# A change to a kernel

A Trainium2 kernel in Tile. Each change is traced through the code before it is run; then its result is given, and at the end why.

## The inputs

From the reference program:

~~~python
D_MODEL = 1024
BATCH = 1
SEQ = 512
DEPTH = 2
GRID_W = 64
CTX_LEN = 256
HEAD_DIM = 64
NA_HEADS = 8
NA_WIDTH = NA_HEADS * HEAD_DIM
WIN_R = 8
WIN_C = 16
GQA_Q_HEADS = 8
GQA_KV_HEADS = 2
GQA_GROUP = GQA_Q_HEADS // GQA_KV_HEADS
GQA_WIDTH = GQA_Q_HEADS * HEAD_DIM
GQA_KV_WIDTH = GQA_KV_HEADS * HEAD_DIM
Q_BLOCK = 128
ROPE_THETA = 10000.0
ROT_AXIS = HEAD_DIM // 2
EPS = 1e-6
SPLIT_SIZES = (NA_WIDTH, NA_WIDTH, GQA_KV_WIDTH, GQA_KV_WIDTH,
               NA_WIDTH, GQA_WIDTH, NA_WIDTH, GQA_WIDTH, D_MODEL, D_MODEL)
KV_COLS = 2 * NA_WIDTH + 2 * GQA_KV_WIDTH
IN_COLS = sum(SPLIT_SIZES)
NORM_EPS = 1e-6
CONV_K = 4
ATTN_HEADS = 8
ATTN_HEAD_DIM = 64
ATTN_WIDTH = ATTN_HEADS * ATTN_HEAD_DIM
DILATED_PATTERNS = ((128, 1), (512, 4), (2048, 16))
ATTN_BLOCK = 128
LRU_WIDTH = D_MODEL // 2
LRU_BLOCKS = 8
LRU_C = 8.0
AB_IN = 3 * ATTN_WIDTH + 2 * LRU_WIDTH
DN_HEADS = 8
DN_HEAD_DIM = 128
DN_WIDTH = DN_HEADS * DN_HEAD_DIM
DN_CHUNK = 64
XA_HEADS = 4
N_MEM = 256
def setup_inputs(seed=0):
    out = dict(first_inputs(seed))
    for name, value in second_inputs(seed + 1).items():
        if name != "x":
            out[name + "_2"] = value
    return out
def setup_inputs(seed=0):
    import zlib
    import numpy as np
    out = dict(_drawn_inputs(seed))
    spreads = {}
    factors = {'norm_g': 2.904,
     'q_norm_a': 8.0,
     'k_norm_a': 8.0,
     'q_norm_b': 8.0,
     'k_norm_b': 8.0,
     'rpb': 8.0,
     'ffn1_norm_2': 4.397,
     'mix_norm_2': 2.752,
     'xa_norm_2': 8.0,
     'xa_mem_norm_2': 8.0,
     'ffn2_norm_2': 5.421,
     'lru_b_a_2': 8.0,
     'lru_b_x_2': 8.0,
     'dn_o_norm_2': 5.628,
     'final_norm_2': 2.786}
    for name, (base, spread) in spreads.items():
        noise = np.random.default_rng([zlib.crc32(name.encode()), seed]).standard_normal(out[name].shape)
        drawn = base * np.exp(spread * noise) if base else spread * noise
        out[name] = __import__('jax').numpy.asarray(drawn.astype(out[name].dtype))
    for name, factor in factors.items():
        out[name] = (out[name] * factor).astype(out[name].dtype)
    return out
~~~

## The kernel

This version passes the check below. Parts that the changes do not touch are left out, as marked.

~~~python
from contextlib import ExitStack
from itertools import islice
import concourse.bass as bass
import concourse.tile as tile
from concourse import mybir
from concourse._compat import with_exitstack
F32 = mybir.dt.float32
F32R = mybir.dt.float32r
I32 = mybir.dt.int32
AF = mybir.ActivationFunctionType
OP = mybir.AluOpType
AX = mybir.AxisListType
P = 128
D = 1024
NCH = 8
S = 512
# ... lines 17 to 29 left out
for _n, _w in (("ident", 128), ("perm", 128), ("triu", 128), ("incl", 128),
# ... lines 31 to 42 left out
for _n, _w in (("c", 8), ("c_ctx", 8), ("norm_g", 16), ("b_ada", 48), ("xa_mem_norm_2", 16),
               ("ffn1_norm_2", 16), ("mix_norm_2", 16), ("xa_norm_2", 16), ("ffn2_norm_2", 16),
               ("final_norm_2", 8), ("lru_conv_w_2", 16), ("lru_conv_b_2", 4), ("lru_b_a_2", 4),
               ("lru_b_x_2", 4), ("lru_lambda_2", 4), ("dn_o_norm_2", 1), ("dn_conv_w_2", 96)):
# ... lines 47 to 49 left out
class Net:
    def __init__(self, ctx, tc, I):
        self.ctx, self.tc, self.nc, self.I = ctx, tc, tc.nc, I
        self.cp = ctx.enter_context(tc.tile_pool(name="cp", bufs=1))
        self.sm = ctx.enter_context(tc.tile_pool(name="sm", bufs=3))
        self.wst = ctx.enter_context(tc.tile_pool(name="wst", bufs=3))
        self.whi = ctx.enter_context(tc.tile_pool(name="whi", bufs=4))
        self.wlo = ctx.enter_context(tc.tile_pool(name="wlo", bufs=4))
        self.dp = ctx.enter_context(tc.tile_pool(name="dp", bufs=1, space=bass.MemoryType.DRAM))
        self.pp = ctx.enter_context(tc.tile_pool(name="pp", bufs=1, space=bass.MemoryType.PSUM))
        self.nps = self.nprod = 0
    def psum(self, tag="ps"):
        if tag is None:
            tag = ("p3", "pS", "p3", "pT", "p3", "pS", "p1", "po")[self.nps % 8]
            self.nps += 1
        elif tag == "ps":
            tag = ("p3", "p3", "p3", "p1")[self.nprod % 4]
            self.nprod += 1
        return self.pp.tile([P, 512], F32, name=tag, tag=tag, bufs=dict(p3=3, p1=1, pS=2, pT=1, po=1)[tag])
    def dram(self, shape, name):
        return self.dp.tile(shape, F32, name=name, tag=name)
    def setup(self):
        nc, I = self.nc, self.I
# ... lines 73 to 76 left out
        self.ident = self.c["ident"]
# ... lines 78 to 82 left out
        self.col = {n: cols[:, a:b] for n, (a, b) in _COL.items()}
# ... lines 84 to 92 left out
        s = self.wst.tile([P, 1024], F32, name="ws", tag="ws")[:, :n]
        self.nc.sync.dma_start(s, src)
        h = self.whi.tile([P, 1024], F32R, name="wh", tag="wh")[:, :n]
# ... lines 96 to 106 left out
    def rsqrt(self, src, n, mul, add, bufs=3):
# ... lines 108 to 121 left out
    def rows(self, r, ts, out):
        ps = self.psum()
        n = len(ts)
        for i, t in enumerate(ts):
            self.nc.tensor.transpose(ps[:, i * P:(i + 1) * P], r[:, t:t + 1].to_broadcast([P, P]), self.ident)
# ... lines 127 to 137 left out
def during(gen, extra):
    for i, _ in enumerate(gen):
        if extra.get(i):
            extra[i]()
        yield
def weave(gens):
    n = max(c for _, c in gens)
    left = [[g, c, 0] for g, c in gens]
# ... lines 146 to 154 left out
class Start:
    def __init__(self, net):
        self.net = net
# ... lines 158 to 163 left out
    def silu_c(self):
        net, nc = self.net, self.net.nc
        s = net.sm.tile([P, 8, 2], F32, name="silc", tag="silc", bufs=1)
        for i, n in enumerate(("c", "c_ctx")):
            nc.scalar.activation(s[:, :, i], net.col[n], AF.Silu)
# ... lines 169 to 171 left out
    def ada(self, l, pool):
        net, nc = self.net, self.net.nc
        steps = []
        st = {}
        def piece(g, q):
# ... lines 177 to 183 left out
                    nc.tensor.matmul(st["ps"][:4, :], self.sT[:, 2 * q + k, :], w[:, k, :],
                                     start=(q == 0 and k == 0 and i == 0), stop=(q == 3 and k == 1 and i == 1))
# ... lines 186 to 192 left out
            if g == 5 and q == 3:
                mod = self.mod[l]
                b = net.col["b_ada"][:, 24 * l:24 * l + 24]
                nc.vector.tensor_tensor(mod, st["mod"][:, :48].rearrange("p (a b) -> p a b", b=2),
                                        b.unsqueeze(2).to_broadcast([P, 24, 2]), op=OP.add)
                g_ = net.col["norm_g"][:, 8 * l:8 * l + 8]
# ... lines 199 to 201 left out
        for g in range(6):
            for q in range(4):
                steps.append(lambda g=g, q=q: piece(g, q))
        return steps
    def memory(self, pool):
        net, nc = self.net, self.net.nc
# ... lines 208 to 215 left out
        ps = net.psum(None)
# ... lines 217 to 223 left out
    def kv(self, l, pool):
        net, nc = self.net, self.net.nc
        steps = []
        st = {}
        def prep():
            mh = pool.tile([P, 8, L], F32R, name="mh", tag="mh", bufs=1)
            ml = pool.tile([P, 8, L], F32R, name="ml", tag="ml", bufs=1)
            g = net.col["xa_mem_norm_2"][:, 8 * l:8 * l + 8]
# ... lines 232 to 259 left out
        for j in range(8):
            steps.append(lambda j=j: kpiece(j))
        for g in range(2):
            for q in range(4):
                steps.append(lambda g=g, q=q: vpiece(g, q))
        return steps
class Block1:
    def __init__(self, net, start, ctx):
        self.net, self.start = net, start
# ... lines 269 to 282 left out
        net, nc = self.net, self.net.nc
        n = xs[0].shape[1]
        nt = n // P
        ps = net.psum()
# ... lines 287 to 293 left out
    def modulated(self, xs, l, i):
        net, nc = self.net, self.net.nc
        A, B = self.start.A[l], self.start.mod[l]
        n = xs[0].shape[1]
        out = []
        for c, x in enumerate(xs):
            nc.vector.tensor_scalar(x, x, A[:, c, i:i + 1], B[:, c, i:i + 1], op0=OP.mult, op1=OP.add)
# ... lines 301 to 303 left out
            out.append((hi, lo))
# ... lines 305 to 316 left out
        net, nc = self.net, self.net.nc
# ... lines 318 to 337 left out
    def stacked(self, src, nt, name):
        net, nc = self.net, self.net.nc
# ... lines 340 to 343 left out
        for t0 in range(0, nt, 4):
            n = min(4, nt - t0)
            ps = net.psum()
            for i in range(n):
                nc.tensor.transpose(ps[:, i * P:(i + 1) * P], hl[:, t0 + i, :].bitcast(F32), net.ident)
# ... lines 349 to 351 left out
        net, nc = self.net, self.net.nc
# ... lines 353 to 362 left out
    def weighted(self, po, p, parts, n0=0):
        net, nc = self.net, self.net.nc
        parts = sorted(parts, key=lambda a: a[0] - a[1])
        for g0 in range(0, len(parts), 4):
# ... lines 367 to 369 left out
            for i, (a, b, _) in enumerate(g):
                nc.tensor.transpose(ps[:b - a, i * P:(i + 1) * P], p[:, a:b], net.ident)
# ... lines 372 to 382 left out
            for i, (a, b, v) in enumerate(g):
                nc.tensor.matmul(po, pT[:b - a, i * P:(i + 1) * P], v,
                                 start=g0 + i == 0, stop=g0 + i == len(parts) - 1)
    def ctx_queries(self, qA, kA, kB, sums, po, vparts):
        net, nc = self.net, self.net.nc
        ps_ = []
        def first():
# ... lines 390 to 398 left out
            ps_.append(p)
        def second():
            for b in range(2):
                self.weighted(po()[:, (4 + b) * HD:(5 + b) * HD], ps_[0],
# ... lines 403 to 410 left out
    def head_out(self, po, sums, nt, o):
        net, nc = self.net, self.net.nc
# ... lines 413 to 415 left out
        nc.vector.tensor_tensor(o, po[:, :nt * HD].rearrange("p (t d) -> p t d", d=HD),
                                r.unsqueeze(2).to_broadcast([P, nt, HD]), op=OP.mult)
    def na_proj(self, l, u):
        net, nc = self.net, self.net.nc
# ... lines 420 to 447 left out
        net = self.net
# ... lines 449 to 453 left out
    def na_bias(self, base):
# ... lines 455 to 457 left out
        for j0, w, m0 in ((8, 192, 0), (0, 256, 192), (0, 192, 448)):
# ... lines 459 to 462 left out
            out.append(bias[:, :w + L])
        return out
    def na_unit(self, l, u, kn, qn, vr, vs):
        net, nc = self.net, self.net.nc
# ... lines 467 to 474 left out
    def na_head(self, l, i, nq, kn, qn, vr, vs, base, o):
        net, nc = self.net, self.net.nc
        hs = slice(i * HD, (i + 1) * HD)
        st = {}
        def po():
            if "po" not in st:
                st["po"] = net.psum("po")
            return st["po"]
# ... lines 483 to 501 left out
        def second(b):
# ... lines 503 to 510 left out
            self.weighted(po()[:, b * HD:(b + 1) * HD], p, parts)
            if b == nq - 1:
                self.head_out(po(), sums, nq, o[:, :nq, hs])
        items = [(lambda b=b: first(b), lambda b=b: second(b)) for b in range(4)]
        if l == 0:
            c = {}
            def cfirst():
                c["f"] = self.ctx_queries(st["qA"], st["kA"], st["kB"], sums, po, [vr[:, 4, hs], vr[:, 5, hs]])
                c["f"][0]()
            def csecond():
                c["f"][1]()
                self.head_out(po(), sums, nq, o[:, :nq, hs])
            items.append((cfirst, csecond))
        return items
    def gqa_tables(self, l):
        net, nc = self.net, self.net.nc
# ... lines 527 to 555 left out
        net, nc = self.net, self.net.nc
# ... lines 557 to 566 left out
        net = self.net
# ... lines 568 to 575 left out
        net, nc = self.net, self.net.nc
# ... lines 577 to 586 left out
    def gqa_head(self, l, i, nq, kA, kB, qn, vs, o):
        net, nc = self.net, self.net.nc
        hs = slice(i * HD, (i + 1) * HD)
        st = {}
        def po():
            if "po" not in st:
                st["po"] = net.psum("po")
            return st["po"]
# ... lines 595 to 612 left out
        def finish():
            nc.vector.tensor_tensor(tot[:, :4], sums[:, 0, :4], sums[:, 1, :4], op=OP.add)
            self.head_out(po(), tot, nq, o[:, :nq, hs])
        def second(b):
            self.weighted(po()[:, b * HD:(b + 1) * HD], st[b],
                          [(t * P, (t + 1) * P, vs[t]) for t in range(NT)])
            if b == nq - 1:
                finish()
        items = [(lambda b=b: first(b), lambda b=b: second(b)) for b in range(4)]
        if l == 0:
            c = {}
            def cfirst():
                c["f"] = self.ctx_queries(st["qA"], kA, kB, tot, po, vs[4:])
                c["f"][0]()
            def csecond():
                c["f"][1]()
                finish()
            items.append((cfirst, csecond))
# ... lines 631 to 634 left out
        net, nc = self.net, self.net.nc
# ... lines 636 to 643 left out
    def gated(self, l, u, n_):
        net, nc = self.net, self.net.nc
# ... lines 646 to 652 left out
        for f in range(2):
            hi = self.bp.tile([P, n_], F32R, name="ath", tag="at", bufs=8)
            lo = self.bp.tile([P, n_], F32R, name="atl", tag="at", bufs=8)
            for t0, n in ((0, 4), (4, nq - 4)):
# ... lines 657 to 659 left out
                for i in range(n):
                    nc.tensor.transpose(ps[:, i * P:(i + 1) * P], o[:, t0 + i, f * P:(f + 1) * P], net.ident)
                sl = slice(t0 * P, (t0 + n) * P)
                net.split(ps[:, :n * P], hi[:, sl], lo[:, sl])
            out.append((hi, lo))
# ... lines 665 to 667 left out
    def fm(self, w, xs, l):
        out = []
        for a, b in self.ranges(l):
            ps = self.net.psum(None)[:, :b - a]
            self.net.mm3(ps, [(wh, wl, h[:, a:b], lo[:, a:b]) for (wh, wl), (h, lo) in zip(w, xs)])
            out.append((ps, a, b))
        return out
    def fm_h(self, w, l):
        out = []
        for i, (a, b) in enumerate(self.ranges(l)):
            ps = self.net.psum(None)[:, :b - a]
            self.net.mm3(ps, [(wh, wl, h, lo) for (wh, wl), (h, lo) in zip(w, self.h[i])])
            out.append((ps, a, b))
        return out
    def chunk(self, piece, nk):
        wh, wl = piece
        return [(wh[:, k, :], wl[:, k, :]) for k in range(nk)]
    def merge(self, l, emit):
        net, nc, I = self.net, self.net.nc, self.net.I
# ... lines 687 to 689 left out
        for i, (wg, wo) in enumerate((("w_ga", "w_o_a"), ("w_gb", "w_o_b"))):
            gate = []
            for j in range(8):
# ... lines 693 to 695 left out
                gate.append(m)
            at = self.gated(l, 2 * i, n) + self.gated(l, 2 * i + 1, n)
            for j in range(8):
# ... lines 699 to 701 left out
                for po, a, b in self.fm(self.chunk(wop, 8)[(j % 2) * 4:(j % 2) * 4 + 4], at, l):
                    nc.vector.scalar_tensor_tensor(m[:, a:b], m[:, a:b], 1.0, po, op0=OP.add, op1=OP.mult)
                if i == 0:
                    first.append(m)
# ... lines 706 to 709 left out
                merged.append((hi, lo))
# ... lines 711 to 717 left out
        net, nc = self.net, self.net.nc
        with net.tc.tile_pool(name=f"att{l}", bufs=2) as self.bp:
# ... lines 720 to 738 left out
        with net.tc.tile_pool(name=f"mrg{l}", bufs=2) as self.bp:
            emit_scope(self.bp)
    def first(self, pool):
        net, nc = self.net, self.net.nc
        xT = net.I["xT"].rearrange("(c p) t -> p c t", p=P)
        self.x0 = []
        for i, (a, b) in enumerate(((0, S), (S, T))):
            xs, acc = [], pool.tile([P, S], F32, name="acc", tag="acc", bufs=1)
            for c in range(8):
# ... lines 748 to 750 left out
                xs.append(x)
            self.normed(xs, acc, pool)
            self.x0.append(xs)
    def run(self, open_xres):
        net, nc = self.net, self.net.nc
        xT = net.I["xT"].rearrange("(c p) t -> p c t", p=P)
        def middle(pool):
            gate = self.start.gate[0]
            st = {}
            def emit(c, i, ps):
# ... lines 761 to 767 left out
                st["x"].append(x)
# ... lines 769 to 787 left out
class Block2:
    def __init__(self, net, start, xres, ctx):
        self.net, self.start, self.x = net, start, xres
        self.np_ = ctx.enter_context(net.tc.tile_pool(name="norm", bufs=2))
    def norm(self, name, l):
        net, nc = self.net, self.net.nc
        g = net.col[name][:, 8 * l:8 * l + 8] if name else None
        acc = self.np_.tile([P, S], F32, name="acc", tag="acc", bufs=1)
        self.h = []
        for c in range(8):
            if name:
# ... lines 799 to 802 left out
                self.h.append((hi, lo))
# ... lines 804 to 809 left out
        ps = net.psum(None)
# ... lines 811 to 818 left out
    def fm(self, src, xs, ps=None):
        ps = self.net.psum(None) if ps is None else ps
        wh, wl = self.net.weight(src, len(xs))
# ... lines 822 to 824 left out
        net = self.net
# ... lines 826 to 833 left out
    def add(self, c, ps, scale=1.0):
        self.net.nc.vector.scalar_tensor_tensor(self.x[c], ps, scale, self.x[c], op0=OP.mult, op1=OP.add)
    def ffn(self, n, l):
        net, nc = self.net, self.net.nc
        win, wout = net.I[f"{n}_w_in"], net.I[f"{n}_w_out"]
        self.norm(f"{n}_norm_2", l)
        with net.tc.tile_pool(name=f"{n}{l}", bufs=3) as pool:
            for k0, kn in ((0, 8), (8, 8), (16, 6)):
                hid = []
                for j in range(k0, k0 + kn):
# ... lines 844 to 854 left out
                    hid.append((hi, lo))
# ... lines 856 to 876 left out
    def conv(self, ps, w, pool, bias=None):
        net, nc = self.net, self.net.nc
        xp = pool.tile([P, S + 3], F32, name="xp", tag="xp", bufs=2)
# ... lines 880 to 889 left out
    def lru(self, pool):
        net, nc, I = self.net, self.net.nc, self.net.I
        nlam = pool.tile([P, 4], F32, name="nlam", tag="nlam", bufs=1)
        nc.vector.tensor_scalar(nlam, net.col["lru_lambda_2"], -1.0, None, op0=OP.mult)
# ... lines 894 to 897 left out
        for n in "ax":
            hb[n] = pool.tile([P, 4], F32, name=f"hb{n}", tag=f"hb{n}", bufs=1)
            nc.vector.tensor_scalar(hb[n], net.col[f"lru_b_{n}_2"], 0.5, None, op0=OP.mult)
# ... lines 901 to 907 left out
        cw = net.col["lru_conv_w_2"]
        for c in range(4):
            xc = self.conv(self.fm(I["ab_fm"][8 + c], self.h), [cw[:, 4 * i + c:4 * i + c + 1] for i in range(4)],
                           pool, net.col["lru_conv_b_2"][:, c:c + 1])
# ... lines 912 to 928 left out
            hs.append(h)
        out = []
        for c in range(4):
# ... lines 932 to 936 left out
            out.append(hs[c])
        return out
    def dilated(self, pool):
        net, nc, I = self.net, self.net.nc, self.net.I
# ... lines 941 to 943 left out
        for t, ps in enumerate(self.tm(I["ab_v"])):
# ... lines 945 to 948 left out
        for j in range(4):
# ... lines 950 to 957 left out
            for i in range(2):
# ... lines 959 to 967 left out
                po = net.psum("po")
                for b in range(4):
# ... lines 970 to 978 left out
                    for t in range(b + 1):
                        nc.tensor.transpose(pt[:, t * P:(t + 1) * P], p[:, t * P:(t + 1) * P], net.ident)
                    pT = pool.tile([P, S], F32, name="dpT", tag="dpT", bufs=3)
                    (nc.vector.tensor_copy if b % 2 else nc.scalar.copy)(pT[:, :n], pt[:, :n])
                    for t in range(b + 1):
                        nc.tensor.matmul(po[:, b * HD:(b + 1) * HD], pT[:, t * P:(t + 1) * P], v[:, t, hs],
# ... lines 985 to 987 left out
                nc.vector.tensor_tensor(o[:, :, hs], po[:, :4 * HD].rearrange("p (t d) -> p t d", d=HD),
                                        r.unsqueeze(2).to_broadcast([P, 4, HD]), op=OP.mult)
        return o
    def transposed(self, o, at, scale=None):
        net, nc = self.net, self.net.nc
        ps = net.psum(None)
        for t in range(4):
            nc.tensor.transpose(ps[:, t * P:(t + 1) * P], o[:, t, at:at + P], net.ident)
# ... lines 996 to 1002 left out
    def mixer0(self):
        net = self.net
        self.norm("mix_norm_2", 0)
        with net.tc.tile_pool(name="mix0", bufs=2) as pool:
# ... lines 1007 to 1009 left out
            for y in hs:
                hi, lo = self.pair()
                net.split(y, hi, lo)
                xs.append((hi, lo))
            for c in range(8):
                self.add(c, self.fm(net.I["ab_w_out"][c], xs))
    def decays(self, pool):
        net, nc, I = self.net, self.net.nc, self.net.I
        ps = net.psum(None)
# ... lines 1019 to 1022 left out
        for t in range(4):
            nc.tensor.transpose(pt[:, t * 16:(t + 1) * 16], ab[:, t * P:(t + 1) * P], net.ident[:16, :16])
# ... lines 1025 to 1049 left out
    def proj(self, src, out):
        ps = self.net.psum("pS")
        wh, wl = self.net.weight(src, 8)
        for k in range(8):
            self.net.mm3(ps, [(wh[:, k, :], wl[:, k, :], *self.h[k])], first=k == 0, last=k == 7)
            if k < 7:
                yield
        out["ps"] = ps
    def head(self, h, hd, pool, late):
        net, nc, I = self.net, self.net.nc, self.net.I
        cw = net.col["dn_conv_w_2"]
        q4 = lambda a: a.rearrange("p (t d) -> p t d", d=P)
        bc = lambda a: a.unsqueeze(2).to_broadcast([P, 4, P])
        tl = lambda name, bufs: pool.tile([P, S], F32, name=name, tag=f"dn{name}", bufs=bufs)
        ones = net.c["ones"][:, 0:1]
        def across(ps, src):
            for t in range(4):
                nc.tensor.transpose(ps[:, t * P:(t + 1) * P], src(t), net.ident)
            return ps
        cols = lambda a: lambda t: a[:, t * P:(t + 1) * P]
        xT = {}
        def conv(n):
            j = {"q": 0, "k": 8, "v": 16}[n] + h
            yield from self.proj(I["dn_qkv"][j], hd)
            xc = self.conv(hd["ps"], [cw[:, 24 * a + j:24 * a + j + 1] for a in range(4)], pool)
            xT[n] = tl(n + "T", 3 if n != "v" else 1)
            nc.scalar.activation(xT[n], xc, AF.Silu)
            yield
        yield from during(conv("k"), {5: late})
        yield from conv("q")
        if h == 0:
            self.decays(pool)
        dc = {n: a[:, :, h] for n, a in self.dc.items()}
        ps = across(net.psum("p3"), lambda t: dc["gc"][:, t:t + 1].to_broadcast([P, P]))
        e = tl("e", 1)
        nc.vector.tensor_tensor(q4(e), q4(ps), net.c["incl"].unsqueeze(1).to_broadcast([P, 4, P]), op=OP.add)
        for t in range(4):
            nc.scalar.activation(e[:, t * P:(t + 1) * P], e[:, t * P:(t + 1) * P], AF.Exp, bias=dc["ngc"][:, t:t + 1])
        yield
        pn = net.psum("p3")
        def squares(i, n):
            sq = tl("sq", 1)
            nc.scalar.activation(sq, xT[n], AF.Square)
            for t in range(4):
                nc.tensor.matmul(pn[:, 4 * i + t:4 * i + t + 1], sq[:, t * P:(t + 1) * P], ones, start=True, stop=True)
        squares(0, "k")
        yield
        z = tl("z", 3)
        yield from during(self.proj(I["dn_z"][h], hd), {4: lambda: squares(1, "q")})
        r = pool.tile([P, 8], F32, name="dr", tag="dr", bufs=4)
        nc.vector.tensor_copy(r, net.rsqrt(pn[:, :8], 8, 1.0, 1e-6))
        rk, rq = r[:, 0:4], r[:, 4:8]
        rb = pool.tile([P, 4], F32, name="rkb", tag="rkb", bufs=4)
        nc.vector.tensor_tensor(rb, rk, dc["beta"], op=OP.mult)
        s = pool.tile([P, 4], F32, name="dns", tag="dns", bufs=3)
        nc.vector.tensor_tensor(s, rk, dc["dk"], op=OP.mult)
        w = pool.tile([P, 4], F32, name="nw", tag="nw", bufs=4)
        nc.vector.scalar_tensor_tensor(w, rb, -1.0, dc["egc"], op0=OP.mult, op1=OP.mult)
        nc.gpsimd.tensor_tensor(out=q4(e), in0=q4(e), in1=bc(rk), op=OP.mult)
        nc.vector.tensor_tensor(z, hd["ps"], self.rb, op=OP.mult)
        nc.scalar.activation(z, z, AF.Silu)
        yield
        U, A, X = tl("U", 2), tl("A", 3), tl("X", 2)
        def product(m, n):
            ps = net.psum("p3")
            for t in range(4):
                sl = slice(t * P, (t + 1) * P)
                nc.tensor.matmul(ps[:, sl], xT["k"][:, sl], xT[n][:, sl], start=True, stop=True)
            nc.vector.tensor_tensor(m, ps, e, op=OP.mult)
        def scaled():
            ps = across(net.psum("p3"), lambda t: rb[:, t:t + 1].to_broadcast([P, P]))
            nc.vector.tensor_tensor(U, U, ps, op=OP.mult)
            nc.gpsimd.tensor_tensor(out=q4(X), in0=q4(U), in1=self.lev[:, :P].unsqueeze(1).to_broadcast([P, 4, P]),
                                    op=OP.mult)
            nc.gpsimd.tensor_tensor(out=q4(X), in0=net.ident.unsqueeze(1).to_broadcast([P, 4, P]), in1=q4(X),
                                    op=OP.subtract)
        yield from during(conv("v"), {1: lambda: product(U, "k"), 2: scaled, 3: lambda: product(A, "q")})
        def late():
            vb, kd = tl("vb", 3), tl("kd", 3)
            nc.vector.tensor_tensor(q4(kd), q4(across(net.psum("p3"), cols(xT["k"]))), bc(s), op=OP.mult)
            nc.vector.tensor_tensor(q4(vb), q4(across(net.psum("p3"), cols(xT["v"]))), bc(dc["beta"]), op=OP.mult)
            hd.update(kd=kd, vb=vb)
        hd.update(X=X, kT=xT["k"], qT=xT["q"], U=U, A=A, z=z, w=w, rq=rq, egc=dc["egc"], egl=dc["egl"], late=late)
    def inverse(self, hd, pool):
        net, nc = self.net, self.net.nc
        mm = nc.tensor.matmul
        q4 = lambda a: a.rearrange("p (t d) -> p t d", d=P)
        tl = lambda name, bufs: pool.tile([P, S], F32, name=name, tag=f"dn{name}", bufs=bufs)
        lev = lambda l: self.lev[:, l * P:(l + 1) * P].unsqueeze(1).to_broadcast([P, 4, P])
        U = hd["U"]
        X, Z = hd["X"], tl("Z", 1)
        ps = net.psum("pT")
        for t in range(4):
            nc.tensor.transpose(ps[:, t * P:(t + 1) * P], X[:, t * P:(t + 1) * P], net.ident)
        nc.scalar.activation(Z, ps, AF.Copy)
        for l in range(1, 7):
            n = 1 << l
            half = lambda a, i: a.rearrange("p (m two b) -> p m two b", two=2, b=n)[:, :, i, :]
            dense = lambda a: a.rearrange("p (m b) -> p m b", b=n)
            tiles = [slice(t * P, (t + 1) * P) for t in range(4)]
            B, W = tl("B", 2), tl("W", 2)
            nc.gpsimd.memset(W, 0.0)
            nc.gpsimd.tensor_tensor(out=q4(B), in0=q4(U), in1=lev(l), op=OP.mult)
            yield
            pw = net.psum("pT")
            for t, sl in enumerate(tiles):
                mm(dense(pw[:, t * 64:(t + 1) * 64]), B[:, sl], half(Z[:, sl], 0), start=True, stop=True)
            nc.scalar.activation(half(W, 0), dense(pw[:, :256]), AF.Copy)
            yield
            px = net.psum("p1")
            for t, sl in enumerate(tiles):
                mm(dense(px[:, t * 64:(t + 1) * 64]), W[:, sl], half(X[:, sl], 1), start=True, stop=True)
            if l < 6:
                for t, sl in enumerate(tiles):
                    mm(dense(px[:, 256 + t * 64:256 + (t + 1) * 64]), X[:, sl], half(W[:, sl], 0), start=True, stop=True)
            nc.vector.tensor_tensor(half(X, 1), half(X, 1), dense(px[:, :256]), op=OP.subtract)
            if l < 6:
                nc.vector.tensor_tensor(half(Z, 0), half(Z, 0), dense(px[:, 256:]), op=OP.subtract)
    def steps(self, h, hd, pool):
        net, nc = self.net, self.net.nc
        mm = nc.tensor.matmul
        small = lambda name, bufs=2: pool.tile([P, P], F32, name=name, tag=f"st{name}", bufs=bufs)
        q4 = lambda a: a.rearrange("p (t d) -> p t d", d=P)
        o = pool.tile([P, S], F32, name="o", tag="dno", bufs=1)
        state = None
        for t in range(4):
            sl = slice(t * P, (t + 1) * P)
            ps = net.psum("po")
            R = hd["vb"][:, sl]
            if t:
                mm(ps[:, 0:P], hd["kT"][:, sl], state, start=True, stop=True)
                mm(ps[:, P:2 * P], hd["qT"][:, sl], state, start=True, stop=True)
                R = small("R")
                nc.vector.scalar_tensor_tensor(R, ps[:, 0:P], hd["w"][:, t:t + 1], hd["vb"][:, sl],
                                               op0=OP.mult, op1=OP.add)
                oq = small("oq")
                nc.scalar.activation(oq, ps[:, P:2 * P], AF.Copy, scale=hd["egc"][:, t:t + 1])
                yield
            mm(ps[:, 2 * P:3 * P], hd["X"][:, sl], R, start=True, stop=True)
            vn = small("vn")
            nc.scalar.activation(vn, ps[:, 2 * P:3 * P], AF.Copy)
            yield
            mm(ps[:, 3 * P:4 * P], hd["A"][:, sl], vn, start=True, stop=True)
            if t < 3:
                mm(ps[:, 0:P], hd["kd"][:, sl], vn, start=True, stop=True)
                new = small("state", 2)
                if t:
                    nc.vector.scalar_tensor_tensor(new, state, hd["egl"][:, t:t + 1], ps[:, 0:P],
                                                   op0=OP.mult, op1=OP.add)
                else:
                    nc.vector.tensor_copy(new, ps[:, 0:P])
                state = new
            if t:
                nc.vector.tensor_tensor(o[:, sl], ps[:, 3 * P:4 * P], oq, op=OP.add)
            else:
                nc.vector.tensor_copy(o[:, sl], ps[:, 3 * P:4 * P])
            yield
        sq = pool.tile([P, S], F32, name="sq", tag="dnosq", bufs=1)
        nc.scalar.activation(sq, o, AF.Square)
        ss = net.small([P, 4], "oss")
        nc.vector.tensor_reduce(ss, q4(sq), AX.X, OP.add)
        rq = net.small([P, 4], "orq")
        nc.vector.tensor_scalar(rq, hd["rq"], DN_SCALE, None, op0=OP.mult)
        nc.vector.tensor_tensor(ss, ss, rq, op=OP.mult)
        nc.vector.tensor_tensor(ss, ss, rq, op=OP.mult)
# ... lines 1215 to 1227 stand in the diff
        with net.tc.tile_pool(name="mix1", bufs=2) as pool:
            self.lev = pool.tile([P, 7 * P], F32, name="lev", tag="lev", bufs=1)
            nc.sync.dma_start(self.lev, I["lev"])
            hds = [{} for _ in range(8)]
            self.y = [None] * 8
            xs = {}
            def output(k0, k1):
                for k in range(k0, k1):
                    xs[k] = self.pair()
                    net.split(self.y[k], *xs[k])
                    yield
                for c in range(8):
                    ps = net.psum("p3")
                    wh, wl = net.weight(I["dn_w_out"][c, :, k0 * P:k1 * P], k1 - k0)
                    for k in range(k0, k1):
                        net.mm3(ps, [(wh[:, k - k0, :], wl[:, k - k0, :], *xs[k])], first=k == k0, last=k == k1 - 1)
                        if k % 2:
                            yield
                    self.add(c, ps)
            part = output(0, 6)
            with net.tc.manual_schedule(engines={mybir.EngineType.PE}):
# ... lines 1249 to 1255 stand in the diff
                        gens.append((self.head(s, hds[s], pool, hds[s - 1]["late"] if s else None), 36))
                    if s == 8:
                        hds[7]["late"]()
                        gens.append((islice(part, 18), 18))
# ... lines 1260 to 1265 stand in the diff
        net, nc, I = self.net, self.net.nc, self.net.I
        self.norm("xa_norm_2", l)
        with net.tc.tile_pool(name=f"xa{l}", bufs=2) as pool:
            kv = []
            for n, src in (("k", self.start.kd[l]), ("v", self.start.vd[l])):
                s = pool.tile([P, 2048], F32, name="kvs", tag="kvs", bufs=1)
                nc.sync.dma_start(s, src)
                hi = pool.tile([P, 2048], F32R, name="kvh", tag=f"{n}h", bufs=1)
                lo = pool.tile([P, 2048], F32R, name="kvl", tag=f"{n}l", bufs=1)
                net.split(s, hi, lo)
                kv.append((hi, lo))
            (kh, kl), (vh, vl) = kv
            rs = pool.tile([P, 4], F32, name="rs", tag="rs", bufs=1)
            nc.vector.tensor_scalar(rs, self.r, 1.0 / 16, None, op0=OP.mult)
            qs = []
            for j in range(8):
                ps = self.fm(I["xa_wq"][l, j], self.h)
                hi = pool.tile([P, S], F32R, name="xqh", tag="xq", bufs=16)
                lo = pool.tile([P, S], F32R, name="xql", tag="xq", bufs=16)
                net.split(ps, hi, lo)
                qs.append((hi, lo))
            xs = []
            for h in range(4):
                pt = [net.psum("pT"), net.psum("po")]
                sums = net.small([P, 4], "xsum")
                for b in range(4):
                    sl = slice(b * P, (b + 1) * P)
                    ps = net.psum("pS")[:, :L]
                    net.mm3(ps, [(qs[2 * h + i][0][:, sl], qs[2 * h + i][1][:, sl],
                                  kh[:, (2 * h + i) * L:(2 * h + i + 1) * L],
                                  kl[:, (2 * h + i) * L:(2 * h + i + 1) * L]) for i in range(2)])
                    m = net.small([P, 1], "mxa")
                    nc.vector.tensor_reduce(m, ps, AX.X, OP.max)
                    nc.vector.scalar_tensor_tensor(m, m, -1.0, rs[:, b:b + 1], op0=OP.mult, op1=OP.mult)
                    p = pool.tile([P, L], F32, name="xp", tag="xpp", bufs=4)
                    nc.scalar.activation(p, ps, AF.Exp, bias=m, scale=rs[:, b:b + 1], accum_out=sums[:, b:b + 1])
                    r = net.small([P, 1], "rxa")
                    nc.vector.reciprocal(r, sums[:, b:b + 1])
                    nc.vector.tensor_scalar(p, p, r, None, op0=OP.mult)
                    for i in range(2):
                        nc.tensor.transpose(pt[i][:, sl], p[:, i * P:(i + 1) * P], net.ident)
                pT = []
                for i in range(2):
                    hi = pool.tile([P, S], F32R, name="xph", tag="xpT", bufs=8)
                    lo = pool.tile([P, S], F32R, name="xpl", tag="xpT", bufs=8)
                    net.split(pt[i], hi, lo)
                    pT.append((hi, lo))
                for d in range(2):
                    at = [slice(i * D + (2 * h + d) * P, i * D + (2 * h + d + 1) * P) for i in range(2)]
                    ps = net.psum()
                    net.mm3(ps, [(vh[:, at[i]], vl[:, at[i]], pT[i][0], pT[i][1]) for i in range(2)])
                    hi, lo = self.pair()
                    net.split(ps, hi, lo)
                    xs.append((hi, lo))
            for c in range(8):
                self.add(c, self.fm(I["xa_wo"][l, c], xs))
    def final(self, out):
        net, nc = self.net, self.net.nc
        self.norm(None, 0)
        with net.tc.tile_pool(name="fin", bufs=3) as pool:
            for c in range(8):
                y = pool.tile([P, S], F32, name="y", tag="y")
                nc.vector.scalar_tensor_tensor(y, self.x[c], net.col["final_norm_2"][:, c:c + 1], self.rb,
                                               op0=OP.mult, op1=OP.mult)
                nc.sync.dma_start(out[c * P:(c + 1) * P, :], y)
def model(ctx, tc, I, out, stop=None):
    net = Net(ctx, tc, I)
    net.setup()
    xstack = ctx.enter_context(ExitStack())
    with ExitStack() as one:
        st = Start(net)
        b1 = Block1(net, st, one)
        with tc.tile_pool(name="start", bufs=2) as pool:
            st.silu_c()
            st.memory(pool)
            b1.first(pool)
            interleave(st.ada(0, pool), st.kv(0, pool))
            b1.h = [b1.modulated(b1.x0[i], 0, i) for i in range(2)]
            interleave(st.ada(1, pool), st.kv(1, pool))
        def open_xres():
# ... lines 1346 to 1368 left out
def _constants():
# ... lines 1370 to 1372 left out
    c = {"ident": (i == j), "perm": ((i + 64) % P == j), "triu": (i <= j),
# ... lines 1374 to 1392 left out
    for b, k0, w in ((0, 0, 24), (1, 8, 32), (3, 40, 24)):
# ... lines 1394 to 1396 left out
        na.append(np.repeat(np.where((ck >= cs) & (ck < cs + 16), 0.0, BIG), 8, axis=1))
# ... lines 1398 to 1453 left out
_INS = ["x", "c", "ctx", "c_ctx", "w_ada", "b_ada", "norm_g", "w_in", "q_norm_a", "k_norm_a", "q_norm_b", "k_norm_b",
# ... lines 1455 to 1457 left out
        "lru_lambda_2", "ab_w_out_2", "dn_w_in_2", "dn_conv_w_2", "dn_a_log_2", "dn_dt_bias_2", "dn_o_norm_2",
# ... lines 1459 to 1477 left out
~~~

## The check

Each version is built for the chip and then run in the instruction-level simulator with its race detector on. The run must end, and the outputs must be finite and agree with the reference within bounds. A version can fail by a data race, a semaphore race, a deadlock, NaN or inf, wrong values, a read of memory that it has not written, or a refusal by the build. The simulator fills memory that was never written with NaN and refuses most reads of bytes that still belong to an earlier tile. Tile gives a tile its slot at its first write; tiles of one tag take their slots in the order in which the code first writes them, while other ready work may be reordered; a deadlock over slots is found when the kernel is built.

## Change 1, to the kernel above

~~~diff
--- before.py
+++ after.py
@@ -1215,13 +1215,14 @@
         r = net.rsqrt(ss, 4, 1.0 / P, EPS)
         nc.vector.tensor_tensor(rq, r, rq, op=OP.mult)
         nc.gpsimd.tensor_tensor(out=q4(o), in0=q4(o), in1=rq.unsqueeze(2).to_broadcast([P, 4, P]), op=OP.mult)
-        yield
-        ps = net.psum("po")
-        for t in range(4):
-            nc.tensor.transpose(ps[:, t * P:(t + 1) * P], o[:, t * P:(t + 1) * P], net.ident)
-        y = pool.tile([P, S], F32, name="y", tag="dny", bufs=8)
-        nc.vector.scalar_tensor_tensor(y, ps, net.col["dn_o_norm_2"], hd["z"], op0=OP.mult, op1=OP.mult)
-        self.y[h] = y
+        def finish():
+            ps = net.psum("p3")
+            for t in range(4):
+                nc.tensor.transpose(ps[:, t * P:(t + 1) * P], o[:, t * P:(t + 1) * P], net.ident)
+            y = pool.tile([P, S], F32, name="y", tag="dny", bufs=8)
+            nc.vector.scalar_tensor_tensor(y, ps, net.col["dn_o_norm_2"], hd["z"], op0=OP.mult, op1=OP.mult)
+            self.y[h] = y
+        hd["finish"] = finish
     def mixer1(self):
         net, nc, I = self.net, self.net.nc, self.net.I
         self.norm("mix_norm_2", 1)
@@ -1249,7 +1250,7 @@
                 for s in range(10):
                     gens = []
                     if 2 <= s:
-                        gens.append((self.steps(s - 2, hds[s - 2], pool), 14))
+                        gens.append((during(self.steps(s - 2, hds[s - 2], pool), {3: hds[s - 3].get("finish")}), 13))
                     if 1 <= s <= 8:
                         gens.append((self.inverse(hds[s - 1], pool), 14))
                     if s < 8:
@@ -1260,6 +1261,7 @@
                     if s == 9:
                         gens.append((part, 14))
                     weave(gens)
+            hds[7]["finish"]()
             for _ in output(6, 8):
                 pass
     def cross(self, l):
~~~

### Trace

1. Hunks in order.
 - Hunk 1, `steps`: drops one `yield`. The four transposes of `o` (tag `dno`, bufs=1), the write of `y` (tag `dny`, bufs=8) and the store into `self.y[h]` move into a closure, `finish`. Its PSUM tag changes from `po` (1 slot) to `p3` (3 slots). The closure is kept in `hd["finish"]`.
 - Hunk 2, `mixer1` loop: `steps(s - 2)` is wrapped in `during(..., {3: hds[s - 3].get("finish")})`, and its count goes from 14 to 13.
 - Hunk 3: `hds[7]["finish"]()` is called after the loop and before `output(6, 8)`.

2. Names and indices. At s=2, `hds[s - 3]` is `hds[-1]`, that is `hds[7]`, still `{}`, so `.get` gives None and `if extra.get(i):` skips it. At s=3 it is `hds[0]`, whose "finish" was set at the tail of `steps(0)` in stage 2. At s=9 it is `hds[6]`. Head 7 is finished by hunk 3. Each head is therefore finished exactly once, and no key is missing provided every generator reaches its tail.

3. Counts. In `steps`, t=0 yields twice (after `vn` and at the end of the trip), and t=1, 2, 3 yield three times each, giving 2 + 9 = 11. One more advance runs the tail, making 12. The old form had 12 yields and a tail, 13 advances under a stated 14. The new 13 keeps the same spare advance. The inner lines of `weave` are left out, but the margin is unchanged.

4. Is `self.y[5]` set before `output(0, 6)` splits it? In stage 8 `part` splits y[5] on its 6th advance out of 18. `finish(5)` runs on the 4th advance of `steps(6)`, out of 13. In proportion, 4/13 = 0.308 and 6/18 = 0.333, and `steps` is appended to `gens` first. A proportional weave puts `finish(5)` first, though narrowly. The exact rule is in left-out lines, so this is probable rather than proven.

5. `z` lifetime: `z = tl("z", 3)`. Head h writes its z in stage h, and `finish(h)` reads it in stage h+3. In that same stage head h+3 wants the fourth z tile, which takes the slot of z_h. Head h+3 first writes z after 8 advances (conv k), 8 (conv q), 2 single yields and 7 yields of the z projection, so on about advance 26 of 36. `finish(h)` comes on advance 4 of 13, about advance 11 of 36. The read precedes the new write in code order, so this closes.

6. Operands of `finish`. The transposes read SBUF `o` and `ident` and write PSUM. The VectorE instruction has one tensor from PSUM (`ps`), one from SBUF (`hd["z"]`), and a [P, 1] pointer scalar. The Trainium skill's PSUM page allows VectorE one tensor input from PSUM, so the operands are legal. `dny` has 8 slots for 8 heads, so none is recycled.

7. `o` lifetime. The unchanged line is `o = pool.tile([P, S], F32, name="o", tag="dno", bufs=1)`. Before the change, the transposes of o_h were issued inside `steps(h)`, before `steps(h+1)` began. Now they are issued inside `steps(h+1)`. Where does o_{h+1} receive its first write? Take s=3, `steps(1)`:
 - advance 1 (i=0): mm X·R into `po`, copy to `vn`.
 - advance 2 (i=1): mm A·vn into `ps[:, 3 * P:4 * P]`, mm kd·vn, `tensor_copy(new, ps[:, 0:P])`, then `nc.vector.tensor_copy(o[:, sl], ps[:, 3 * P:4 * P])`. This is the first write of o_1.
 - advance 3 (i=2): t=1, a new `ps = net.psum("po")`, mm kT·state, mm qT·state, R, `oq`.
 - advance 4 (i=3): mm X·R, `vn`, and then `finish(0)` with its transposes of o_0.
 So o_1 is first written two advances before the last readers of o_0 are issued.

8. Consequence for the `dno` slot. A tile takes its slot at its first write, and there is one slot. The copy into o_1 must wait until o_0 is released, and that release depends on every accessor of o_0, the transposes of `finish(0)` included. Can the scheduler step round this by running those transposes early? Around the loop stands `with net.tc.manual_schedule(engines={mybir.EngineType.PE})`, which by its name holds TensorE to the order of the code. The transposes then come after the t=1 matmuls of `steps(1)`.

9. Do the t=1 matmuls depend on the blocked copy? R at t=1 is separate VectorE work and could be moved past the blocked copy, so VectorE order alone does not close a loop. PSUM does: `po` has bufs=1 in `dict(p3=3, p1=1, pS=2, pT=1, po=1)`. The t=0 `po` tile is read by the very copy into o_1 (`ps[:, 3 * P:4 * P]`). The t=1 `po` tile takes its slot at `mm(ps[:, 0:P], hd["kT"][:, sl], state, ...)`, which must wait for the t=0 tile to be released.

10. The cycle:
 - mm kT·state (t=1, head 1) waits for the t=0 `po` tile to be released;
 - that release waits for `tensor_copy(o[:, sl], ps[:, 3 * P:4 * P])` of head 1;
 - that copy waits for the only `dno` slot, held by o_0;
 - o_0 is released only after the transposes in `finish(0)`;
 - those transposes stand behind mm kT·state in TensorE order.
 No timing removes it. It occurs first at s=3, the first stage with a real `finish`. The other tiles do not help: `ststate` has 2 slots, `stvn` 2, and `p3` plays no part in the loop.

11. Remaining places. `hds[7]["finish"]()` stands outside the manual-schedule block, after `steps(7)` has ended and with no later o tile, so it is harmless. The `p3` tile of `finish` is written and evacuated within one call, so it holds no slot across a yield.

12. Weighing. The single `dno` slot, written by the next head before the previous head's deferred transposes are issued, closes a wait loop through the single `po` bank. It is met at s=3 whatever the timing, and a deadlock over slots is found when the kernel is built. The y[5] order of step 4 comes later and probably holds. The one reservation is that `manual_schedule` is taken to fix TensorE order, as its name says; were TensorE free to advance the transposes, the loop could open. The forecast is a deadlock.

Verdict before the run: it deadlocks (chance of passing: 6 in 100).

### Result

The version deadlocked.

~~~text
DeadlockException: Deadlock detected!
Tile wh_28275 (needed by I-28277, InstActivation from kernel.py::89) is waiting for a slot of tag 'wh' (without tag= or offset=, a tile's tag is its name) of pool 'whi' (bufs=4); all of that tag's slots are held by wh_27817, wh_27921, wh_28038, wh_28157.
Tile W_27943 (needed by I-27944, InstMemset from kernel.py::1151) is waiting for a slot of tag 'dnW' of pool 'mix1' (bufs=2); all of that tag's slots are held by W_27811, W_27866.
Tile ws_28613 (needed by I-28614, InstDMACopy from kernel.py::94) is waiting for a slot of tag 'ws' (without tag= or offset=, a tile's tag is its name) of pool 'wst' (bufs=3); all of that tag's slots are held by ws_28273, ws_28377, ws_28494.
Tile o_27798 (needed by I-27831, InstTensorCopy from kernel.py::1205) is waiting for a slot of tag 'dno' of pool 'mix1' (bufs=1); all of that tag's slots are held by o_27347.
Tile B_27990 (needed by I-27993, InstTensorTensor from kernel.py::1152) is waiting for a slot of tag 'dnB' of pool 'mix1' (bufs=2); all of that tag's slots are held by B_27865, B_27942.
Tile xp_28246 (needed by I-28247, InstMemset from kernel.py::880) is waiting for a slot of tag 'xp' (without tag= or offset=, a tile's tag is its name) of pool 'mix1' (bufs=2); all of that tag's slots are held by xp_27898, xp_27997.
Tile po_27847 (needed by I-27848, InstMatmult from kernel.py::1180) is waiting for a slot of tag 'po' (without tag= or offset=, a tile's tag is its name) of pool 'pp' (bufs=1); all of that tag's slots are held by po_27799.
If the tiles on a line above must be live at the same time, raise bufs= for their tag or give some of them another tag.
  line 1477, in kernel: build(nc, arrays, (D, S))
  line 1465, in build: with tile.TileContext(nc, schedule_with_timeline_sim=True) as tc, ExitStack() as ctx:
~~~

## Trying a fix

Steps 7 to 10 found this fault. The message's `dno` line shows `o_27798` waiting for the slot of `o_27347` at the copy I-27831; its `po` line shows `po_27847`, needed by the matmul I-27848, waiting for `po_27799`. The key 3 in `during` places `finish` too late.

~~~diff
--- before.py
+++ after.py
@@ -1251,5 +1251,5 @@
                     gens = []
                     if 2 <= s:
-                        gens.append((during(self.steps(s - 2, hds[s - 2], pool), {3: hds[s - 3].get("finish")}), 13))
+                        gens.append((during(self.steps(s - 2, hds[s - 2], pool), {0: hds[s - 3].get("finish")}), 13))
                     if 1 <= s <= 8:
                         gens.append((self.inverse(hds[s - 1], pool), 14))
~~~

With key 0, the previous head's transposes are issued after advance 1 and before advance 2 first writes the next `o`. Every reader of the old `dno` tile then precedes the next `po` matmul in TensorE order, so the loop opens. No buffer is added, the stated count stays 13, and the reads of `z` and the write of `y[5]` only come earlier. A `p3` conflict in left-out lines is unlikely, since `finish` evacuates its tile within one call. Chance of passing: 92 in 100.

The patched version passed the check.

The patched version passed, which confirms that `finish` on advance 1, before the first write of the new `o`, opens the loop; it was not run on a chip. The patch cures the fault for the check. It gives up part of the deferral: three advances of delay for the transposes. Raising `dno` to `bufs=2` with key 3 kept is another place to mend; whether the space suffices is not shown.

## Why change 1 failed

The deciding rule comes from the checker's text: a tile takes its slot at its first write. The message shows that the write waits while the tag's slots are held. Before the change, the transposes stood at the end of `steps(h)`, so in code order every reader of `o` came before the first write of the next one, and one `dno` slot was enough. That TensorE keeps code order here is read from the name `manual_schedule` and fits the message.

On a chip. The build stops while the instructions are being ordered, so no program exists and nothing reaches a chip.

The trace in hindsight. The forecast was right, and by the real cause: steps 7 to 10 hold and decide the case.

Step 4 rested on the left-out lines of `weave`. The patched version moves `finish(5)` from advance 4 to advance 1 of 13, so its pass does not test the narrow order against `self.y[5]` that the step weighed. Step 8 took TensorE order from a name; the result fits that reading.

To carry over. When a tile's last readers are deferred into the next iteration of a generator, compare the place of those readers with the next tile's first write under the same tag. If the write comes first and no other slot of the tag is free or comes free before those readers have run, as with `bufs=1`, the write waits for those readers. Then follow what the blocked write itself holds, such as a one-slot PSUM tile needed by earlier work on the readers' engine. If the readers wait for that in turn, the loop is closed: run the readers before the write or raise that tag's `bufs`.
